# Three blocks of attention, gated convolution, mLSTM, normalisation and feed-forward layers

A Trainium2 kernel in Tile, and a series of changes to it. Each change is traced through the code, then its result is given.

The kernel runs a 1024 by 1024 activation through three blocks, keeping close to float32 accuracy in `mm3`, which takes each operand as a high and a low `F32R` part and issues three matmuls per product. `weight` loads 128 by 1024 weight tiles through two raw slots and four high and low slots, and `mmtile` hands out one-bank PSUM tiles under the tags `mm` (two slots), `mf` (one slot) and `tr` (two slots). In block 3, `na_pair` is a generator whose attention passes are the main stream of `weave`; side streams such as `conv_ln`, `zgate` and `conv_pw` advance to a target of `sum(c) / st[2]` steps per main step, in the order listed, and are run to their end afterwards. Intermediate rows go through DRAM tiles such as `z_d` and `y_d`. Dependencies between accesses of a tile follow the order in which the code issues them, and a slot passes on only after the accesses of its earlier tile.

## The inputs

The reference program's inputs, by name, type and shape:

~~~text
x: float32 [1, 1024, 1024]
norm_mix: float32 [1, 1024]
w_in: float32 [1, 1024, 4608]
att_rel_bias: float32 [1, 8, 257]
sgu_norm_gain: float32 [1, 512]
sgu_norm_bias: float32 [1, 512]
sgu_w: float32 [1, 4, 128, 128]
sgu_b: float32 [1, 4, 128]
w_br_att: float32 [1, 512, 1024]
w_br_sgu: float32 [1, 512, 1024]
b_gate: float32 [1, 2, 1024]
w_out: float32 [1, 1024, 1024]
norm_ffn: float32 [1, 1024]
w_ffn_in: float32 [1, 1024, 5632]
w_ffn_out: float32 [1, 2816, 1024]
norm_final: float32 [1024]
p_2: float32 [1, 1, 1024, 256]
w_in_2: float32 [1, 1024, 2832]
b_gate_2: float32 [1, 16]
conv_w_2: float32 [1, 5, 1024]
conv_b_2: float32 [1, 1024]
mlstm_norm_g_2: float32 [1, 512]
attn_sink_2: float32 [1, 8]
w_out_2: float32 [1, 1024, 1024]
ln1_g_2: float32 [1, 1024]
ln1_b_2: float32 [1, 1024]
w_ffn_in_2: float32 [1, 1024, 5632]
w_ffn_out_2: float32 [1, 2816, 1024]
ln2_g_2: float32 [1, 1024]
ln2_b_2: float32 [1, 1024]
w_ple_gate_2: float32 [1, 1024, 1024]
w_ple_proj_2: float32 [1, 256, 1024]
ln_g_3: float32 [1, 1024]
w_in_3: float32 [1, 1024, 3584]
b_in_3: float32 [1, 3584]
dw_w_3: float32 [1, 31, 512]
dw_b_3: float32 [1, 512]
cln_g_3: float32 [1, 512]
cln_b_3: float32 [1, 512]
pw_w_3: float32 [1, 512, 512]
pw_b_3: float32 [1, 512]
rpb_3: float32 [1, 8, 15, 31]
gn_conv_g_3: float32 [1, 512]
gn_att_g_3: float32 [1, 512]
w_out_3: float32 [1, 1024, 1024]
final_g_3: float32 [1024]
~~~

## The kernel

This version passes the check below. Parts that the changes do not touch are left out, as marked.

~~~python
import math
from contextlib import ExitStack
import numpy as np
import concourse.bass as bass
import concourse.tile as tile
from concourse import mybir
from concourse._compat import with_exitstack
F32 = mybir.dt.float32
F32R = mybir.dt.float32r
AF = mybir.ActivationFunctionType
ALU = mybir.AluOpType
AX = mybir.AxisListType
PSUM = bass.MemoryType.PSUM
DRAM = bass.MemoryType.DRAM
P = 128
S = 1024
D = 1024
NT = S // P
KD = D // P
HS = S // 2
F_TILES = 2816 // P
LAST = 4
BIG = 1e30
EPS = 1e-6
@with_exitstack
def kernel_body(ctx: ExitStack, tc: tile.TileContext, a, out, blocks=(1, 2, 3)):
# ... lines 27 to 32 left out
    def pool(name, bufs=1, space=None, side=None, c=ctx):
        kw = {} if space is None else {"space": space}
        if side:
            kw["side"] = side
        if space is not DRAM:
            kw["reuse_waits"] = "tile"
        return c.enter_context(tc.tile_pool(name=name, bufs=bufs, **kw))
    def f(ap):
        return ap.bitcast(F32)
    def row_bcast(src, n, off=0):
        return bass.AP(tensor=src.tensor, offset=src.offset + off, ap=[[0, P], [1, n]])
    const = pool("const")
    wp = pool("wp")
    ps = pool("ps", space=PSUM)
    dram = pool("dram", space=DRAM)
    sq_c = const.tile([P, 4, P], F32, name="sq_c")
    nc.scalar.dma_start(sq_c, a["squares"])
    ident = sq_c[:, 0]
    mhalf = const.tile([P, 1], F32, name="mhalf")
    nc.vector.memset(mhalf, -0.5)
    eps_c = const.tile([P, 1], F32, name="eps_c")
    nc.vector.memset(eps_c, EPS)
    cols = const.tile([P, a["cols"].shape[1]], F32, name="cols")
    nc.scalar.dma_start(cols, a["cols"])
    COL = a["col_at"]
    half = const.tile([P, COL["halved"]], F32, name="half")
    nc.vector.tensor_scalar(out=half, in0=cols[:, 0:COL["halved"]], scalar1=0.5, scalar2=None, op0=ALU.mult)
    def col(name, i, src=None):
        o = COL[name] + i
        return (cols if src is None else src)[:, o:o + 1]
    def weight(src, pl=wp, bufs=4):
        raw = wp.tile([P, 1024], F32, name="w_raw", tag="w_raw", bufs=2)
        nc.sync.dma_start(raw, src)
        hi = pl.tile([P, 1024], F32R, name="w_hi", tag="w_hi", bufs=bufs)
        lo = pl.tile([P, 1024], F32R, name="w_lo", tag="w_lo", bufs=bufs)
        nc.vector.tensor_copy(hi, raw)
        nc.gpsimd.tensor_tensor(out=lo, in0=raw, in1=f(hi), op=ALU.subtract)
        return hi, lo
    def mm3(out_, terms, start=True, stop=True):
        n = len(terms)
        for i, ((lh, ll), (rh, rl)) in enumerate(terms):
            mm(out_, lh, rh, start=start and i == 0, stop=False)
            mm(out_, lh, rl, start=False, stop=False)
            mm(out_, ll, rh, start=False, stop=stop and i == n - 1)
    lane, turn = ["any"], [0]
    def mmtile(tag=None, bufs=2, shape=(P, 512)):
        if tag is None:
            tag = lane[0]
            if tag == "any":
                turn[0] += 1
                tag = ("mm", "mf", "mm")[turn[0] % 3]
            bufs = {"mm": 2, "mf": 1, "co": 3}[tag]
            if tag == "co":
                return pl_s[0].tile(list(shape), F32, name=tag, tag=tag, bufs=bufs)
        return ps.tile(list(shape), F32, name=tag, tag=tag, bufs=bufs)
    class on:
        def __init__(self, name):
            self.name = name
        def __enter__(self):
            self.old, lane[0] = lane[0], self.name
        def __exit__(self, *_):
            lane[0] = self.old
    def kslice(w, k, n=P):
        return tuple(t[:, k * n:(k + 1) * n] for t in w)
    def xslice(x, k, c0, c1):
        return tuple(t[:, k, c0:c1] for t in x)
    def fm(w, xh, nk=KD, k0=0, pt=None, start=True, stop=True):
        pt = mmtile() if pt is None else pt
        mm3(pt, [(kslice(w, k0 + k), xslice(xh, k, 0, HS)) for k in range(nk)], start, stop)
        return pt
    def split(hi, lo, src, scale=1.0, bias=None, eng=nc.vector):
        if bias is None:
            act(out=hi, in_=src, func=AF.Copy, scale=scale)
            if scale == 1.0:
                eng.tensor_tensor(out=lo, in0=src, in1=f(hi), op=ALU.subtract)
            else:
                stt(out=lo, in0=src, scalar=scale, in1=f(hi), op0=ALU.mult, op1=ALU.subtract)
        else:
            act(out=hi, in_=src, func=AF.Identity, bias=bias)
            stt(out=lo, in0=src, scalar=bias, in1=f(hi), op0=ALU.add, op1=ALU.subtract)
    def rstd_of(pl, ssum, n, eps, tag="rstd"):
        r = pl.tile([P, 1], F32, name=tag, tag=tag, bufs=4)
        ts(out=r, in0=ssum, scalar1=1.0 / n, scalar2=eps, op0=ALU.mult, op1=ALU.add)
        nc.gpsimd.tensor_tensor(out=r, in0=r, in1=mhalf, op=ALU.pow)
        return r
    def to_fm(xn, x_fm, t, nk=KD):
        hi, lo = x_fm[t // 4]
        c0 = (t % 4) * P
        for g in range(0, nk, 4):
            pt = mmtile("tr", 2)
            for j in range(4):
                nc.tensor.transpose(pt[:, j * P:(j + 1) * P], xn[:, (g + j) * P:(g + j + 1) * P], ident)
            pv = pt.rearrange("p (a b) -> p a b", a=4)
            split(hi[:, g:g + 4, c0:c0 + P], lo[:, g:g + 4, c0:c0 + P], pv)
    def rms_rows(pl, xt, gain, dst, tag="junk"):
        junk = pl.tile([P, D], F32, name="junk", tag=tag, bufs=1)
        ssum = pl.tile([P, 1], F32, name="ssum", tag="ssum", bufs=4)
        act(out=junk, in_=xt, func=AF.Square, accum_out=ssum)
        r = rstd_of(pl, ssum, D, EPS)
        stt(out=dst, in0=xt, scalar=r, in1=gain, op0=ALU.mult, op1=ALU.mult)
    class Staged:
        def __init__(self, *stages):
            self.stages, self.at, self.items = stages, 0, []
        def __call__(self, *item):
            if item:
                self.items.append(item)
            for k in range(len(self.stages) - 1, -1, -1):
                if 0 <= self.at - k < len(self.items):
                    self.stages[k](*self.items[self.at - k])
            self.at += 1
        def flush(self):
            for _ in self.stages[1:]:
                self()
    class FM:
        def __init__(self, parts):
            self.at = [(p_, j) for p_ in parts for j in range(p_.shape[1])]
        def __getitem__(self, idx):
            p_, k, c = idx
            if isinstance(k, slice):
                part, j = self.at[k.start]
                return part[p_, j:j + k.stop - k.start, c]
            part, j = self.at[k]
            return part[p_, j, c]
    def four(t):
        return t.rearrange("p (k c) -> p k c", c=HS)
    def fm_half(unit, tag):
        return tuple(FM([four(unit(f"{tag}{j}{g}")) for g in range(2)]) for j in range(2))
    def units(pl, n, tag="unit"):
        def unit(name):
            return pl.tile([P, 2048], F32R, name=name, tag=tag, bufs=n)
        return unit
    def same(dst, src, hf):
        return dst[:, hf * HS:(hf + 1) * HS], src
    def to_grid(dst, src, hf):
        d = dst.rearrange("p (c r) -> p c r", r=16)[:, :, 8 * hf:8 * hf + 8]
        return d, src.rearrange("p (r c) -> p c r", r=8)
    def same_rev(dst, src, hf):
        return dst[:, (1 - hf) * HS:(2 - hf) * HS], src[:, ::-1]
    def to_grid_rev(dst, src, hf):
        d, s = to_grid(dst, src, 1 - hf)
        return d, s[:, ::-1, ::-1]
    def heads_q(dst, src, hf, bias=None, view=same, eng=nc.vector):
        for h in range(2):
            o = 64 * h
            hi, sv = view(dst[o:o + 64, h], src[o:o + 64], hf)
            lo, _ = view(dst[64 - o:128 - o, h], src[o:o + 64], hf)
            split(hi, lo, sv, bias=None if bias is None else bias[o:o + 64], eng=eng)
    def heads_k(dst, dlo, src, hf, bias=None, view=same, dup=False):
        for h in range(2):
            o = 64 * h
            b = None if bias is None else bias[o:o + 64]
            hi, sv = view(dst[o:o + 64, h], src[o:o + 64], hf)
            if b is None:
                act(out=hi, in_=sv, func=AF.Copy)
            else:
                act(out=hi, in_=sv, func=AF.Identity, bias=b)
            other = view(dst[64 - o:128 - o, h], src[o:o + 64], hf)[0]
            if dup:
                nc.scalar.copy(other, hi)
            else:
                nc.gpsimd.tensor_copy(other, hi)
            for q in range(2) if dup else (h,):
                d, _ = view(dlo[64 * q:64 * q + 64, h] if dup else dlo[o:o + 64], src[o:o + 64], hf)
                if b is None:
                    tt(out=d, in0=sv, in1=f(hi), op=ALU.subtract)
                else:
                    stt(out=d, in0=sv, scalar=b, in1=f(hi), op0=ALU.add, op1=ALU.subtract)
    def heads_v(dst, vt, nb=NT):
        for g in range(0, nb, 4):
            pt = mmtile("tr", 2)
            for j in range(4):
                nc.tensor.transpose(pt[:, j * P:(j + 1) * P], vt[:, (g + j) * P:(g + j + 1) * P], ident)
            pv = pt.rearrange("p (b h d) -> p h b d", b=4, h=2)
            split(dst[:, :, g:g + 4, 0:64], dst[:, :, g:g + 4, 64:128], pv)
    def attend(*args, **kw):
        for _ in attend_steps(*args, **kw):
            pass
    def attend_steps(pl, qs, qh, ks, kl, vs, bias_of, blocks_of, dst_of, smax=640, sink=None,
               act_norm=False, deep=False, rev=False):
        extra = 1 if sink is not None else 0
        for u in range(NT // 2):
            first = blocks_of(2 * u)[0]
            last = blocks_of(2 * u + 1)[1]
            nb = last - first
            if not act_norm:
                pth, ptl = (pl.tile([P, nb, 2 * P], F32R, name=n, tag=n, bufs=1) for n in ("pth", "ptl"))
            else:
                pth, ptl = (wp.tile([P, nb, 2 * P], F32R, name=n, tag=n, bufs=4) for n in ("w_hi", "w_lo"))
            for z in range(2):
                t = 2 * u + z
                b0, b1 = blocks_of(t)
                w = (b1 - b0) * P
                np_ = 2 if w > 512 else 1
                wn = w // np_
                sp = pl_s[0].tile([P, np_, 512], F32, name="sp", tag="sp", bufs=(3 if deep else 2) if smax < 512 else 1)
                c0 = (NT - 1 - t if rev else t) * P
                qa, qb = qs[:, c0:c0 + P], qh[:, c0:c0 + P]
                q0 = (1 - z if rev else z) * P
                for i in range(np_):
                    c0 = b0 * P + i * wn
                    mm(sp[:, i, :wn], qa, ks[:, c0:c0 + wn], start=True, stop=False)
                    mm(sp[:, i, :wn], qb, kl[:, c0:c0 + wn], start=False, stop=True)
                st = pl.tile([P, smax + extra], F32, name="st", tag="st", bufs=3 if act_norm else 2)
                nmax = pl.tile([P, 1], F32, name="nmax", tag="nmax", bufs=4)
# ... lines 237 to 243 left out
                ssum = pl.tile([P, 1], F32, name="ssum", tag="ssum", bufs=4)
# ... lines 245 to 259 left out
            pv = mmtile("mm", 2)[:, :2 * P] if deep else pl_s[0].tile([P, 2 * P], F32, name="pv", tag="pv", bufs=1)
# ... lines 261 to 269 left out
            part = pl.tile([64, 2 * P], F32, name="part", tag="part", bufs=1)
# ... lines 271 to 278 left out
    def ffn(pl, x_fm, acc, w_in, w_out, before_last, done, group=2):
        pend = None
        def up(fi):
            at = tuple(pl.tile([P, S], F32R, name=f"act_{j}", tag=f"act_{j}", bufs=4) for j in ("hi", "lo"))
            wg, wu = weight(w_in[fi]), weight(w_in[F_TILES + fi])
            for hf in range(2):
                g = fm(wg, x_fm[hf])
                u = fm(wu, x_fm[hf])
                sg = pl.tile([P, HS], F32, name="sg", tag="sg", bufs=1)
# ... lines 288 to 328 left out
    def block1(x_src, begin, finish):
# ... lines 330 to 332 left out
        def new_fm(tag):
            return [fm_half(unit, f"{tag}{hf}") for hf in range(2)]
# ... lines 335 to 337 left out
        attT = rp.tile([P, 4, S], F32, name="attT")
        with ExitStack() as c:
            np1 = pool("norm1", c=c)
            gain = np1.tile([P, D], F32, name="gain")
            for t in range(NT):
                xt = np1.tile([P, D], F32, name="xt", tag="xt", bufs=4)
                nc.sync.dma_start(xt, x_src[t * P:(t + 1) * P])
                if t == 0:
                    nc.scalar.dma_start(gain, row_bcast(a["norm_mix"], D))
                xn = np1.tile([P, D], F32, name="xn", tag="xn", bufs=2)
                rms_rows(np1, xt, gain, xn)
                to_fm(xn, x_fm, t)
        gates_d = dram.tile([16, P, S], F32, name="gates_d")
        with ExitStack() as c:
            ap_ = pool("att1", c=c)
            pl_s[0] = pool("s1", space=PSUM, c=c)
            lane[0] = "mm"
            for hp in range(4):
                wq, wk, wv = (weight(a["w_in"][j * 4 + hp]) for j in range(3))
# ... lines 357 to 359 left out
                kl = ap_.tile([P, S], F32R, name="kl", tag="kl", bufs=2)
                vt = ap_.tile([P, S], F32, name="vt", tag="vt", bufs=1)
# ... lines 362 to 368 left out
                for h in range(2):
                    hd = 2 * hp + h
                    bias = ap_.tile([P, 640], F32, name="bias", tag="bias", bufs=2)
                    nc.scalar.dma_start(bias, bass.AP(tensor=a["rel"].tensor, offset=a["rel"].offset + hd * 767,
# ... lines 373 to 375 left out
                    nc.vector.memset(bias[0:64, 0:64], -BIG)
                    def dst_of(u, src, hp=hp, h=h):
                        return attT[64 * h:64 * h + 64, hp, u * 256:(u + 1) * 256], src
                    attend(ap_, qs[:, h], qs[64 * h:64 * h + 64, h], ks[:, h], kl[64 * h:64 * h + 64],
                           vs[:, h], lambda t: bias[:, (4 - min(t, 4)) * P:],
                           lambda t: (max(0, t - 4), t + 1), dst_of, rev=True)
                for ci in ((0, 1, 2), (3, 4, 5, 6), (7, 8, 9, 10), (11, 12, 13, 14, 15))[hp]:
                    wg = weight(a["w_in"][16 + ci])
                    for hf in range(2):
                        with on("mf"):
                            pt = fm(wg, x_fm[hf])
                        go = ap_.tile([P, HS], F32, name="go", tag="go", bufs=2)
                        act(out=go, in_=pt, func=AF.Tanh, scale=0.5, bias=col("b_gate", ci, half))
                        nc.sync.dma_start(gates_d[ci, :, hf * HS:(hf + 1) * HS], go)
        lane[0] = "any"
        sgu_u = [tuple(unit(f"sgu{hf}{j}").rearrange("p (k c) -> p k c", k=4) for j in range(2)) for hf in range(2)]
        with ExitStack() as c:
            sp_ = pool("sgu", c=c)
            bs_b = sp_.tile([P, 512], F32, name="bs_b")
            nc.scalar.dma_start(bs_b, row_bcast(a["sgu_b"], 512))
            lg = sp_.tile([P, 512], F32, name="lg")
            nc.scalar.dma_start(lg, row_bcast(a["sgu_norm_gain"], 512))
            lb = sp_.tile([P, 512], F32, name="lb")
            nc.scalar.dma_start(lb, row_bcast(a["sgu_norm_bias"], 512))
            wsT = sp_.tile([P, 4, P], F32, name="wsT")
# ... lines 401 to 404 left out
            vln = sp_.tile([P, NT, 512], F32, name="vln")
            uT = sp_.tile([P, 4, S], F32, name="uT")
            wvs = [weight(a["w_vs"][j]) for j in range(4)]
            for t in range(NT):
# ... lines 409 to 411 left out
                layer_norm(sp_, v, v, 512, 1e-6, lg, lb)
            for ui in range(4):
                wu = weight(a["w_in"][12 + ui])
                for hf in range(2):
                    act(out=uT[:, ui, hf * HS:(hf + 1) * HS], in_=fm(wu, x_fm[hf]), func=AF.Gelu_apprx_tanh)
            for g in range(4):
                for hf in range(2):
                    pt = mmtile()
                    for j in range(4):
                        n = hf * 4 + j
                        mm(pt[:, j * P:(j + 1) * P], vln[:, n, g * P:(g + 1) * P], wsT[:, g], start=True, stop=True)
                    mx = sp_.tile([P, 4, P], F32, name="mx", tag="mx", bufs=2)
                    for j in range(4):
                        tt(out=mx[:, j], in0=pt[:, j * P:(j + 1) * P], in1=bs_b[:, g * P:(g + 1) * P], op=ALU.add)
                    mf = mx.rearrange("p a b -> p (a b)")
                    tt(out=mf, in0=mf, in1=uT[:, g, hf * HS:(hf + 1) * HS], op=ALU.mult)
                    split(sgu_u[hf][0][:, g], sgu_u[hf][1][:, g], mf)
        mg = new_fm("mg")
        with ExitStack() as c:
            bp = pool("br", c=c)
            att_u = [tuple(bp.tile([P, 4, HS], F32R, name=f"att{hf}{j}") for j in range(2)) for hf in range(2)]
# ... lines 433 to 437 left out
            for ci in range(8):
                w = weight(a["w_br"][ci])
                for hf in range(2):
                    gs = []
                    for b in range(2):
                        g = bp.tile([P, HS], F32, name="gt", tag="gt", bufs=4)
# ... lines 444 to 454 left out
        h = [hp_.tile([P, D], F32, name=f"h{t}") for t in range(NT)]
        h_fm = new_fm("h1")
        with ExitStack() as c:
            np1 = pool("norm2", c=c)
            gain = np1.tile([P, D], F32, name="gain")
# ... lines 460 to 463 left out
            def norm(t):
                xns[t] = np1.tile([P, D], F32, name="xn", tag="xn", bufs=2)
                rms_rows(np1, h[t], gain, xns[t])
# ... lines 467 to 477 left out
        def before_last():
            mo.close()
            nxt.append(begin())
            np1 = pool("norm3", c=mp)
            gain = np1.tile([P, D], F32, name="gain")
            nc.scalar.dma_start(gain, row_bcast(a["norm_final"], D))
            nxt.append((np1, gain))
# ... lines 485 to 491 left out
    def layer_norm(pl, src, dst, n, eps, g, b):
        nch = (n + 511) // 512
        st = pl.tile([P, nch, 6], F32, name="bn_st", tag="bn_st", bufs=3)
        for i in range(nch):
            nc.vector.bn_stats(out=st[:, i], in_=src[:, i * 512:(i + 1) * 512])
        mv = pl.tile([P, 2], F32, name="bn_mv", tag="bn_mv", bufs=4)
# ... lines 498 to 503 left out
    ALPHA = 2.0 ** 0.25
    x2_d = dram.tile([S, D], F32, name="x2_d")
    def begin2():
        st = ExitStack()
        unit = units(pool("m2", c=st), 8)
        return st, [fm_half(unit, f"x2{hf}") for hf in range(2)]
    def finish1(t, ht, nxt, pl):
        nc.sync.dma_start(x2_d[t * P:(t + 1) * P], ht)
        to_fm(ht, nxt[1], t)
    mix_d = dram.tile([4, P, S], F32, name="mix_d")
    pj_d = [dram.tile([P, S], F32, name=f"pj_d{j}") for j in range(6)]
    pp_d = dram.tile([2, NT, P, HS], F32, name="pp_d")
    rows_d = dram.tile([2, 8, S], F32, name="rows_d")
    dec_d = dram.tile([8, 8], F32, name="dec_d")
    late = []
    def flush():
        while late:
            nc.sync.dma_start(*late.pop(0))
    def gqa(unit, unitb, h):
        with ExitStack() as c:
            gp = pool("gqa", c=c)
            pl_s[0] = pool("s2", space=PSUM, c=c)
            far = gp.tile([P, 384], F32, name="far")
            nc.scalar.dma_start(far, a["far"])
            sink = gp.tile([P, 8], F32, name="sink")
            nc.scalar.dma_start(sink, row_bcast(a["attn_sink_2"], 8))
            ts(out=sink, in0=sink, scalar1=-1.0, scalar2=None, op0=ALU.mult)
            def staged(src):
                r = wp.tile([P, S], F32, name="w_raw", tag="w_raw", bufs=2)
                nc.sync.dma_start(r, src)
                return r
            def halves(x):
                return [x[:, hf * HS:(hf + 1) * HS] for hf in range(2)]
# ... lines 537 to 542 left out
            def load_q(hp):
                qs = two(gp.tile([P, 2048], F32R, name="qs", tag="qs", bufs=1) if hp % 2 else unitb("qs"))
                for hf, v in enumerate(halves(staged(pj_d[2 + hp]))):
                    heads_q(qs, v, hf, eng=nc.gpsimd if hp else nc.vector)
                return qs
# ... lines 548 to 553 left out
            for hp in range(4):
                aT = gp.tile([P, S], F32, name="aT", tag="aT", bufs=2)
                for hh in range(2):
                    hd = 2 * hp + hh
                    kv = hd // 4
                    bias = gp.tile([P, 384], F32, name="bias", tag="bias", bufs=2)
                    nc.gpsimd.tensor_scalar(out=bias, in0=far, scalar1=-(2.0 ** (2 - hd)), scalar2=None, op0=ALU.mult)
                    def bias_of(t):
                        return bias[:, (P if t == 0 else 0):(256 if t == NT - 1 else 384)]
                    def dst_of(u, src, aT=aT, hh=hh):
                        return aT[64 * hh:64 * hh + 64, u * 256:(u + 1) * 256], src
                    attend(gp, qs[:, hh], qs[64 * hh:64 * hh + 64, hh], ks[:, kv], kl[64 * hh:64 * hh + 64, kv],
# ... lines 566 to 582 left out
    def ple_proj(pl):
        p = [weight(a["p_2"][k]) for k in range(2)]
        for n in range(2):
            w = weight(a["w_ple_proj_2"][n, 0])
            for t in range(NT):
                pt = mmtile()
                mm3(pt, [(kslice(x, t), kslice(w, k, 512)) for k, x in enumerate(p)])
                o = pl.tile([P, HS], F32, name="pj", tag="pj", bufs=2)
                act(out=o, in_=pt, func=AF.Copy)
                nc.scalar.dma_start(pp_d[n, t], o)
    def mlstm(x_fm):
        rs = ExitStack()
        lc = pool("mcols", side="right", c=rs)
        acols = lc.tile([P, NT, 2, 4], F32, name="acols")
        wacols = lc.tile([P, NT, 2, 4], F32, name="wacols")
        emcols = lc.tile([P, NT, 2, 4], F32, name="emcols")
        dec = lc.tile([P, 2, 4, NT], F32, name="dec")
        KS = 128.0 ** -0.5
        with ExitStack() as c:
            rp = pool("rows", c=c)
            def row(name):
                return rp.tile([64, S], F32, name=name)
# ... lines 605 to 620 left out
            def scan(o, d0, d1, op0, op1):
                sc = nc.vector.tensor_tensor_scan
                sc(out=o[0:4], data0=d0[0:4], data1=d1[0:4], initial=0.0, op0=op0, op1=op1)
                r = slice(None, None, -1)
                sc(out=o[32:36, r], data0=d0[32:36, r], data1=d1[32:36, r], initial=0.0, op0=op0, op1=op1)
# ... lines 626 to 631 left out
            mp_ = rp.tile([64, NT], F32, name="mp_")
            ml = rp.tile([64, NT], F32, name="ml")
# ... lines 634 to 638 left out
            nc.vector.tensor_copy(ml[32:64], M3[32:64, :, 0])
            def to_cols(dst, src):
                pt = mmtile("tr", 2)
                for ci in range(NT):
                    nc.tensor.transpose(pt[:, ci * 64:(ci + 1) * 64], src[:, ci * P:(ci + 1) * P], ident[0:64, 0:64])
                nc.vector.tensor_copy(dst, pt.rearrange("p (c d r) -> p c d r", c=NT, d=2)[:, :, :, 0:4])
            def bc(x):
                return x.unsqueeze(2).to_broadcast([64, NT, P])
# ... lines 647 to 668 left out
        for tag, n, bufs in (("xp", S + 4, 2), ("qk", S, 3), ("th", S, 1), ("kw0", S, 1), ("kw1", S, 1)):
            lp.tile([P, n], F32, name=tag, tag=tag, bufs=bufs)
        vt = lp.tile([P, NT, 4, V1], F32, name="vt")
# ... lines 672 to 677 left out
        for h in range(4):
            qk = []
            for j in (h, 4 + h):
                w = weight(a["w_in_2"][j])
                xp = lp.tile([P, S + 4], F32, name="xp", tag="xp", bufs=2)
# ... lines 683 to 686 left out
                y = lp.tile([P, S], F32, name="qk", tag="qk", bufs=3)
                th = lp.tile([P, S], F32, name="th", tag="th", bufs=1)
# ... lines 689 to 698 left out
            st = [lp.tile([P, NT, V1], F32, name=f"st{d}", tag=f"st{d}") for d in range(2)]
            W = [lp.tile([P, S], F32, name=f"W{d}", tag=f"W{d}") for d in range(2)]
            qw = [lp.tile([P, S], F32, name=f"qw{d}", tag=f"qw{d}") for d in range(2)]
            kw = [lp.tile([P, S], F32, name=f"kw{d}", tag=f"kw{d}") for d in range(2)]
            hm = lp.tile([P, NT, P], F32, name="hm", tag="hm", bufs=1)
# ... lines 704 to 743 left out
            for d in range(2):
                zero = 0 if d == 0 else NT - 1
                for c0 in range(0, NT, 3):
# ... lines 747 to 754 left out
                    dn = lp.tile([P, 3], F32, name="dn", tag="dn", bufs=4)
# ... lines 756 to 761 left out
                    else:
                        h2 = lp.tile([P, 3, P], F32, name="h2", tag="h2", bufs=1)
# ... lines 764 to 766 left out
            so = lp.tile([P, S], F32, name="so", tag="so", bufs=2)
# ... lines 768 to 772 left out
            mv = lp.tile([P, NT, 2], F32, name="mv", tag="mv")
            rs_ = lp.tile([P, NT], F32, name="rs_", tag="rs_")
            for ci in range(NT):
                bs = lp.tile([P, 6], F32, name="bs", tag="bs", bufs=2)
# ... lines 777 to 783 left out
            hT = lp.tile([P, S], F32, name="hT", tag="hT", bufs=2)
# ... lines 785 to 792 left out
            for j in ((0, 1), (2,), (3,), (4, 5))[h]:
                w = weight(a["w_in_2"][(12, 13, 8, 9, 10, 11)[j]])
                for hf in range(2):
                    pj = lp.tile([P, HS], F32, name="pj", tag="pj", bufs=2)
# ... lines 797 to 803 left out
    def load_fm(r, src, nk, eng=nc.vector):
        for k in range(nk):
            for hf in range(2):
                hi, lo = (x[:, k, 0:HS] for x in r[hf])
                nc.sync.dma_start(f(lo), src[k][:, hf * HS:(hf + 1) * HS])
                act(out=hi, in_=f(lo), func=AF.Copy)
                eng.tensor_tensor(out=lo, in0=f(lo), in1=f(hi), op=ALU.subtract)
    def block2(x2, begin, finish):
# ... lines 812 to 819 left out
        h = [hp_.tile([P, D], F32, name=f"h{t}") for t in range(NT)]
        mix = gqa(unit, unitb, h)
        x_fm = [fm_half(u, "y2") for u in (unitb, unit)]
        with ExitStack() as c:
            np_ = pool("ln1", c=c)
            g, b = (np_.tile([P, D], F32, name=n) for n in ("lng", "lnb"))
# ... lines 826 to 828 left out
            def rows(t):
                for n, ws in enumerate(wss):
                    pt = tm(mix, t, ws)
                    hh = h[t][:, n * 512:(n + 1) * 512]
                    tt(out=hh, in0=hh, in1=pt, op=ALU.add)
            def cols_of(t):
                to_fm(h[t], x_fm, t)
                act(out=h[t], in_=h[t], func=AF.Copy, scale=ALPHA)
# ... lines 837 to 841 left out
        def before_last():
            mo.close()
            nxt.append(begin())
            np_ = pool("ln2", c=hs)
            g, b = (np_.tile([P, D], F32, name=n) for n in ("lng", "lnb"))
            nc.scalar.dma_start(g, row_bcast(a["ln2_g_2"], D))
            nc.scalar.dma_start(b, row_bcast(a["ln2_b_2"], D))
            nxt.append((np_, g, b))
        with ExitStack() as c:
            pp = pool("ple", c=c)
            for n in range(2):
                ws = [weight(a["w_ple_gate_2"][n, j]) for j in range(4)]
                for t in range(NT):
                    pb = pp.tile([P, HS], F32, name="pb", tag="pb", bufs=4)
                    nc.sync.dma_start(pb, pp_d[n, t])
                    pa = tm(x_fm, t, ws)
                    sg = pp.tile([P, HS], F32, name="sg", tag="sg", bufs=2)
# ... lines 859 to 869 left out
    x3_d = dram.tile([S, D], F32, name="x3_d")
    y_d = dram.tile([KD, P, S], F32, name="y_d")
    z_d = dram.tile([KD, P, S], F32, name="z_d")
    cv_d = dram.tile([4, P, S], F32, name="cv_d")
    rpb_d = dram.tile([8, 16, 31 * 16], F32, name="rpb_d")
    g3, xn3 = [None], {}
    def begin3():
        st = ExitStack()
        unit = units(pool("m4", c=st), 8)
        return st, [fm_half(unit, f"x3{hf}") for hf in range(2)]
    def finish2(t, ht, nxt, pl):
        if t == 0:
            g3[0] = pl.tile([P, D], F32, name="g3")
            nc.scalar.dma_start(g3[0], row_bcast(a["ln_g_3"], D))
        nc.sync.dma_start(x3_d[t * P:(t + 1) * P], ht)
        xn3[t] = pl.tile([P, D], F32, name="xn", tag="xn", bufs=3)
        rms_rows(pl, ht, g3[0], xn3[t])
    def finish2_fm(t, ht, nxt, pl):
        to_fm(xn3.pop(t), nxt[1], t)
    def group_norm_gate(pl, vs, gains, zd, yd, tag="sq"):
        z = pl.tile([P, 2, HS], F32, name="z", tag="z", bufs=1)
        nc.scalar.dma_start(z, zd)
        r = pl.tile([P, 2, HS], F32, name="gr", tag="gr", bufs=1)
        for i, v in enumerate(vs):
            sq = pl.tile([P, HS], F32, name="sq", tag=tag, bufs=1)
            act(out=sq, in_=v, func=AF.Square)
            pt = mmtile()
            mm(pt, sq_c[:, 1], sq, start=True, stop=True)
            nc.vector.tensor_copy(r[:, i], pt)
        yield 1
        act(out=r, in_=r, func=AF.Ln, scale=1.0 / 64, bias=eps_c)
        act(out=r, in_=r, func=AF.Exp, scale=-0.5)
        for i, v in enumerate(vs):
            th = pl.tile([P, HS], F32, name="sq", tag=tag, bufs=1)
            act(out=th, in_=z[:, i], func=AF.Tanh, scale=0.5)
            stt(out=z[:, i], in0=th, scalar=1.0, in1=z[:, i], op0=ALU.add, op1=ALU.mult)
            stt(out=r[:, i], in0=v, scalar=gains[i], in1=r[:, i], op0=ALU.mult, op1=ALU.mult)
        if yd is None:
            tt(out=r, in0=r, in1=z, op=ALU.mult)
        else:
            nc.gpsimd.tensor_tensor(out=r, in0=r, in1=z, op=ALU.mult)
            nc.sync.dma_start(yd, r)
        return r
    def block3(x3, begin, finish):
        x_st, x_fm = x3
        w3 = a["w_in_3"]
        TAP, PAD = 31, 15
        POOL_TAPS = 10
# ... lines 918 to 921 left out
        nas, us = ExitStack(), ExitStack()
        np_ = pool("na", side="right", c=nas)
        pl_s[0] = pool("s3", space=PSUM, c=nas)
        mask = np_.tile([P, 768], F32, name="mask")
        nc.scalar.dma_start(mask, a["na_mask"])
        cp = pool("conv", side="right", c=us)
        def glu(i):
            wb, wa = weight(w3[4 + i]), weight(w3[i])
            u = cp.tile([P, S + 2 * PAD], F32, name="u", tag="u", bufs=2)
            nc.gpsimd.memset(u[:, 0:PAD], 0.0)
            nc.gpsimd.memset(u[:, S + PAD:], 0.0)
            for hf in range(2):
                sg = cp.tile([P, HS], F32, name="sg", tag="sg", bufs=1)
# ... lines 935 to 940 left out
        def dwconv(i, u):
            y = cp.tile([P, S], F32, name="cy", tag="cy", bufs=2)
            y2 = cp.tile([P, S], F32, name="y2", tag="y2")
            for k in range(TAP):
# ... lines 945 to 952 left out
                else:
                    pr = cp.tile([P, S], F32, name="pr", tag="pr", bufs=1)
# ... lines 955 to 958 left out
        def conv_ln(cp2, n_fm, hf):
            n_fm.extend(cp2.tile([P, 4, HS], F32R, name=f"cn{j}", tag=f"cn{j}") for j in range(2))
            for t in range(4):
                cv = cp2.tile([P, 4, P], F32, name="cv", tag="cv", bufs=2)
                c0 = (4 * hf + t) * P
                nc.scalar.dma_start(cv, cv_d[:, :, c0:c0 + P].rearrange("i p c -> p i c"))
                pt = mmtile()
                for i in range(4):
                    nc.tensor.transpose(pt[:, i * P:(i + 1) * P], cv[:, i], ident)
                xn = cp2.tile([P, 512], F32, name="xn", tag="xn", bufs=2)
                layer_norm(cp2, pt, xn, 512, EPS, None, None)
                pt = mmtile()
                for i in range(4):
                    nc.tensor.transpose(pt[:, i * P:(i + 1) * P], xn[:, i * P:(i + 1) * P], ident)
                sl = cp2.tile([P, 4, P], F32, name="sl", tag="sl", bufs=1)
                for i in range(4):
                    act(out=sl[:, i], in_=pt[:, i * P:(i + 1) * P], func=AF.Identity, scale=col("cln_g_3", i),
                        bias=col("cln_b_3", i))
                sl = sl.rearrange("p i c -> p (i c)")
                act(out=xn, in_=sl, func=AF.Tanh, scale=0.5)
                stt(out=sl, in0=xn, scalar=1.0, in1=sl, op0=ALU.add, op1=ALU.mult)
                hi, lo = (x[:, :, t * P:(t + 1) * P] for x in n_fm)
                split(hi, lo, sl.rearrange("p (i c) -> p i c", i=4), scale=0.5)
                yield 1
        def conv_pw(cp2, n_fm, hf):
            late = None
            c = slice(hf * HS, (hf + 1) * HS)
            for i in range(0, 4, 2):
                wpw = weight(a["pw_w"][i // 2])
                vs = []
                for j in range(2):
                    pv = fm(wpw, n_fm, nk=4, k0=4 * j)
                    v = cp2.tile([P, HS], F32, name="v", tag=("cv", "xn")[i // 2], bufs=2)
                    act(out=v, in_=pv, func=AF.Identity, bias=col("pw_b_3", i + j))
                    vs.append(v)
                    yield 1
                if late:
                    yield from late
                late = group_norm_gate(cp2, vs, [col("gn_conv_g_3", i + j, half) for j in range(2)],
                                       z_d[i:i + 2, :, c].rearrange("k p c -> p k c"),
                                       y_d[i:i + 2, :, c].rearrange("k p c -> p k c"), "sl")
            yield from late
        def zgate(pl, i):
            j = 8 + i if i < 4 else 20 + i
            wz = weight(w3[j])
            for hf in range(2):
                zr = pl.tile([P, HS], F32, name="zr", tag="zr", bufs=2)
                act(out=zr, in_=fm(wz, x_fm[hf]), func=AF.Identity, bias=col("b_in_3", j))
                nc.sync.dma_start(z_d[i, :, hf * HS:(hf + 1) * HS], zr)
                yield 1
        pend = []
        def na_pair(hp):
            wq, wk, wv = (weight(w3[j * 4 + hp]) for j in (3, 4, 5))
            qs = np_.tile([P, 2, S], F32R, name="qs", tag="qs", bufs=1)
            ks = np_.tile([P, 2, S], F32R, name="ks", tag="ks", bufs=1)
            kl = np_.tile([P, S], F32R, name="kl", tag="kl", bufs=1)
            vs = np_.tile([P, 2, NT, P], F32R, name="vs", tag="vs", bufs=1)
            vt = np_.tile([P, S], F32, name="vt", tag="vt", bufs=1)
            for hf in range(2):
                heads_q(qs, fm(wq, x_fm[hf]), hf, col("b_in_3", 12 + hp), to_grid_rev)
            for hf in range(2):
                heads_k(ks, kl, fm(wk, x_fm[hf]), hf, col("b_in_3", 16 + hp), to_grid)
            if pend:
                for _ in na_gate(*pend.pop()):
                    pass
            for hf in range(2):
                d, sv = to_grid(vt, fm(wv, x_fm[hf]), hf)
                act(out=d, in_=sv, func=AF.Identity, bias=col("b_in_3", 20 + hp))
            heads_v(vs, vt)
            yield "in"
            aT = np_.tile([P, S], F32, name="aT", tag="vt", bufs=1)
            for h in range(2):
                hd = 2 * hp + h
                hk = np_.tile([P, 384], F32, name="hk", tag="hk", bufs=1)
                nc.scalar.dma_start(hk, bass.AP(tensor=rpb_d.tensor, offset=rpb_d.offset + hd * 16 * 496,
                                                ap=[[16, 8], [496, 16], [1, 384]]))
                bias = np_.tile([P, 768], F32, name="bias", tag="bias", bufs=1)
                for j in range(2):
                    sl = slice(384 * j, 384 * (j + 1))
                    stt(out=bias[:, sl], in0=hk, scalar=8.0, in1=mask[:, sl], op0=ALU.mult, op1=ALU.add)
                def bias_of(t):
                    o = 0 if t in (0, NT - 1) else 384
                    return bias[:, o + (P if t == 0 else 0):o + (256 if t == NT - 1 else 384)]
                def dst_of(u, src, aT=aT, h=h):
                    o = aT[64 * h:64 * h + 64].rearrange("p (r c) -> p c r", c=64)[:, 16 * u:16 * u + 16]
                    return o, src.rearrange("p (c r) -> p c r", r=16)
                yield from attend_steps(np_, qs[:, h], qs[64 * h:64 * h + 64, h], ks[:, h], kl[64 * h:64 * h + 64], vs[:, h],
                                        bias_of, lambda t: (max(0, t - 1), min(NT, t + 2)), dst_of, smax=384, rev=True)
            pend.append((hp, aT))
        def na_gate(hp, aT, last=None):
            r = yield from group_norm_gate(
                np_, [aT[:, hf * HS:(hf + 1) * HS] for hf in range(2)], [col("gn_att_g_3", hp, half)] * 2,
                z_d[4 + hp].rearrange("p (k c) -> p k c", k=2),
                None if last else y_d[4 + hp].rearrange("p (k c) -> p k c", k=2))
            if last:
                for hf in range(2):
                    split(last[hf][0][:, 0], last[hf][1][:, 0], r[:, hf])
        def weave(main, *streams):
            left = [[st[0], [g for g, _ in st[1]], 0, sum(c for _, c in st[1]) / st[2]] for st in streams]
            def steps(st, upto):
                while st[1] and (upto is None or st[2] < upto):
                    with on(st[0]):
                        if next(st[1][0], None) is None:
                            st[1].pop(0)
                        else:
                            st[2] += 1
            for i, _ in enumerate(main):
                for st in left:
                    steps(st, st[3] * (i + 1))
            for st in left:
                steps(st, None)
        def conv_in(i):
            u = yield from glu(i)
            dwconv(i, u)
        lane[0] = "mm"
        for i in range(2):
            weave((), ("mf", [(conv_in(i), 2)], 1))
        p0 = na_pair(0)
        next(p0)
        weave(p0, ("mf", [(conv_in(2), 2), (conv_in(3), 2), (zgate(np_, 4), 2), (zgate(np_, 0), 2)], 8))
        us.close()
        with ExitStack() as c:
            cp2 = pool("conv2", side="right", c=c)
            n_fm = [[], []]
            p1 = na_pair(1)
            next(p1)
            weave(p1, ("mf", [(conv_ln(cp2, n_fm[0], 0), 4)], 4),
                  ("mm", [(zgate(np_, i), 2) for i in (5, 1, 2, 3)] + [(conv_pw(cp2, n_fm[0], 0), 6)], 8))
            p2 = na_pair(2)
            next(p2)
            weave(p2, ("mf", [(conv_ln(cp2, n_fm[1], 1), 4)], 4),
                  ("mm", [(zgate(np_, i), 2) for i in (6, 7)] + [(conv_pw(cp2, n_fm[1], 1), 6)], 8))
            p3 = na_pair(3)
            next(p3)
        x_st.close()
        with ExitStack() as c:
            yp = pool("y3", c=c)
            unit = units(yp, 4)
            sev = [yp.tile([P, 3, HS], F32R, name="y3", tag="y3", bufs=4) for _ in range(4)]
            last = [[yp.tile([P, 1, HS], F32R, name="y7", tag="y7", bufs=4) for j in range(2)] for hf in range(2)]
            y_fm = [tuple(FM([four(unit("y3a")), sev[2 * hf + j], last[hf][j]]) for j in range(2)) for hf in range(2)]
            load_fm(y_fm, y_d, KD - 1)
            h = [yp.tile([P, D], F32, name=f"h{t}") for t in range(NT)]
            for t in range(NT):
                nc.scalar.dma_start(h[t], x3_d[t * P:(t + 1) * P])
            def w_out(t, n, ws, **kw):
                hh = h[t][:, n * 512:(n + 1) * 512]
                tt(out=hh, in0=hh, in1=tm(y_fm, t, ws, **kw), op=ALU.add)
            def known():
                for n in range(2):
                    ws = [weight(a["w_out_3"][n, j]) for j in range(3)]
                    for t in range(NT):
                        w_out(t, n, ws)
                        yield 1
            weave(p3, ("any", [(known(), 16)], 8))
            lane[0] = "any"
            for _ in na_gate(*pend.pop(), last):
                pass
            g = np_.tile([P, D], F32, name="fg", tag="qs", bufs=1)
            nc.scalar.dma_start(g, row_bcast(a["final_g_3"], D))
            ws = [weight(a["w_out_3"][n, 3]) for n in range(2)]
            for t in range(NT):
                for n in range(2):
                    w_out(t, n, ws[n:n + 1], k0=6)
                rms_rows(np_, h[t], g, h[t], "ks")
                finish[0](t, h[t])
        nas.close()
    def to_out(t, ht, *_):
        nc.sync.dma_start(out[t * P:(t + 1) * P], ht)
    def start(nxt, finish):
        with tc.tile_pool(name="xin", bufs=2) as pl:
            for t in range(NT):
                xt = pl.tile([P, D], F32, name="xt")
                nc.sync.dma_start(xt, a["x"][t * P:(t + 1) * P])
                for fn in finish:
                    fn(t, xt, nxt, pl)
        return nxt
# ... lines 1136 to 1145 left out
def _fm(w):
    k, n = w.shape
    return w.reshape(k // P, P, n // P, P).transpose(2, 1, 0, 3).reshape(n // P, P, k)
def _tm(w):
    k, n = w.shape
    return w.reshape(k // 256, 2, P, n // 512, 512).transpose(3, 0, 2, 1, 4).reshape(n // 512, k // 256, P, 1024)
def _colv(v):
    return v.reshape(-1, P).T
# ... lines 1154 to 1221 left out
_NAMES = ["squares", "cols", "x", "norm_mix", "w_in", "w_vs", "rel", "sgu_norm_gain", "sgu_norm_bias", "sgu_wT", "sgu_b",
# ... lines 1223 to 1226 left out
def kernel(**inputs):
# ... lines 1228 to 1233 left out
    for name in _NAMES:
        v = data[name]
        arrays[f"in_{name}_dram"] = v
        args[name] = nc.dram_tensor(f"in_{name}_dram", v.shape, mybir.dt.from_np(v.dtype), kind="ExternalInput").ap()
    out = nc.dram_tensor("out_0_dram", (S, D), F32, kind="ExternalOutput").ap()
# ... lines 1239 to 1243 left out
~~~

## The check

Each version is built for the chip and then run in the instruction-level simulator with its race detector on. The run must end, and the outputs must be finite and agree with the reference within bounds. A version can fail by a data race (a PSUM bank conflict among them), a semaphore race, a deadlock, NaN or inf, wrong values, a read of memory that it has not written, or a refusal by the build. The simulator fills memory that was never written with NaN and refuses most reads of bytes that still belong to an earlier tile. Tile gives a tile its slot at its first write; tiles of one tag take their slots in the order in which the code first writes them, while other ready work may be reordered; a deadlock over slots is found when the kernel is built.

## Change 1, to the kernel above

~~~diff
--- before.py
+++ after.py
@@ -1082,12 +1082,12 @@
             n_fm = [[], []]
             p1 = na_pair(1)
             next(p1)
-            weave(p1, ("mf", [(conv_ln(cp2, n_fm[0], 0), 4)], 4),
-                  ("mm", [(zgate(np_, i), 2) for i in (5, 1, 2, 3)] + [(conv_pw(cp2, n_fm[0], 0), 6)], 8))
+            weave(p1, ("mm", [(zgate(np_, i), 2) for i in (5, 1, 2, 3)] + [(conv_pw(cp2, n_fm[0], 0), 6)], 8),
+                  ("mf", [(conv_ln(cp2, n_fm[0], 0), 4)], 5))
             p2 = na_pair(2)
             next(p2)
-            weave(p2, ("mf", [(conv_ln(cp2, n_fm[1], 1), 4)], 4),
-                  ("mm", [(zgate(np_, i), 2) for i in (6, 7)] + [(conv_pw(cp2, n_fm[1], 1), 6)], 8))
+            weave(p2, ("mm", [(zgate(np_, i), 2) for i in (6, 7)] + [(conv_pw(cp2, n_fm[1], 1), 6)], 8),
+                  ("mf", [(conv_ln(cp2, n_fm[1], 1), 4)], 4))
             p3 = na_pair(3)
             next(p3)
         x_st.close()
~~~

In the weaves over `p1` and `p2`, the "mm" stream of `zgate` and `conv_pw` is now listed before the "mf" stream of `conv_ln`, whose divisor in the first weave becomes 5. Two things are to be checked: whether all four column blocks of `n_fm` are written before `conv_pw` first reads them in each weave, and whether `cv`, `xn` and `sl` slots pass between `conv_ln` and `conv_pw` without a cycle.

`weave` calls `steps` on each stream in list order, with the target rate × (i + 1). Over `p1` the "mm" rate is 14 / 8 = 1.75 and the "mf" rate 4 / 5 = 0.8. Eight `zgate` yields come first, so `conv_pw` starts with the ninth "mm" step, at i = 4; "mf" made its fourth step at i = 3, where its target is 3.2. `n_fm[0]` is complete.

Over `p2` the rates are 10 / 8 = 1.25 and 4 / 4 = 1, and four `zgate` yields come first. After i = 2 the streams have made four and three steps. At i = 3 the "mm" target is 5 and "mm" runs first, so `conv_pw` begins. Its `fm` reads `xslice(x, k, 0, HS)`, columns 0 to 511, while `conv_ln` has split only columns 0 to 383. `mm3` reads the high part first: `cn0` has one slot, whose columns 384 to 511 still hold the first weave's tile.

As for `cv`, `xn` and `sl`, `conv_ln` holds none across a yield, and when its last step over `p2` asks for `cv`, `conv_pw` holds only one of the two slots, so no cycle forms. The matmul reads stale columns.

Verdict: it reads memory that it has not written, or goes out of bounds.

Result: the version read memory that it had not written, or went out of bounds.

~~~text
RuntimeError: Attempt to read data for sbuf tensor cn0_23306 (id: 2468) accessed memory that's potentially conflicting with
  - cn0_22213 (line 960, id: 2303)
~~~

## Change 2, to the kernel above

~~~diff
--- before.py
+++ after.py
@@ -893,7 +893,7 @@
         for i, v in enumerate(vs):
             sq = pl.tile([P, HS], F32, name="sq", tag=tag, bufs=1)
             act(out=sq, in_=v, func=AF.Square)
-            pt = mmtile()
+            pt = mmtile("mf", 1)
             mm(pt, sq_c[:, 1], sq, start=True, stop=True)
             nc.vector.tensor_copy(r[:, i], pt)
         yield 1
@@ -1013,7 +1013,7 @@
             ks = np_.tile([P, 2, S], F32R, name="ks", tag="ks", bufs=1)
             kl = np_.tile([P, S], F32R, name="kl", tag="kl", bufs=1)
             vs = np_.tile([P, 2, NT, P], F32R, name="vs", tag="vs", bufs=1)
-            vt = np_.tile([P, S], F32, name="vt", tag="vt", bufs=1)
+            vt = np_.tile([P, S], F32, name="vt", tag="pth", bufs=1)
             for hf in range(2):
                 heads_q(qs, fm(wq, x_fm[hf]), hf, col("b_in_3", 12 + hp), to_grid_rev)
             for hf in range(2):
~~~

The change gives the PSUM tile in `group_norm_gate` the explicit tag `mf` with one buffer, and moves `vt` in `na_pair` to the tag `pth`. Two things are to be checked: whether `vt` and the `pth` tiles of `attend_steps` hold their one slot in turn, each released before the next first write, and whether every holder of the single `mf` slot is read out before the next needs it.

`vt` is 1024 floats, 4096 bytes per partition. With `blocks_of` giving `max(0, t - 1)` to `min(NT, t + 2)`, `pth` has `nb` of 3 or 4, at most 4 × 256 floats, also 4096 bytes, so the slot does not grow. `heads_v(vs, vt)` issues the last reads of `vt` before `yield "in"`, and `attend_steps` takes its first `pth` after that. `pth` is local to that generator, and `weave` exhausts the pair before the next `na_pair` is made. Every holder's reads are therefore issued before the next first write. `aT` alone remains under `vt`; `na_gate` reads it before the next pair's attention writes its own.

`mmtile("mf", 1)` asks for the bank that the "mf" lane already uses with one buffer. In `group_norm_gate` each `pt` is copied out by `nc.vector.tensor_copy(r[:, i], pt)` before the next is taken. `conv_ln` reads its first `pt` inside `layer_norm` and its second by `act` into `sl`, both before its yield; `zgate` reads by `act` before its yield. The `conv_in` streams end with the weave over `p0`, before any gate. In the lane "any", `w_out` reads its tile in the `tt` that adds it to `hh`. No holder waits on a later one.

Verdict: it passes the check.

Result: the version passed the check.

## Change 3, to the kernel above

~~~diff
--- before.py
+++ after.py
@@ -1083,7 +1083,7 @@
             p1 = na_pair(1)
             next(p1)
             weave(p1, ("mf", [(conv_ln(cp2, n_fm[0], 0), 4)], 4),
-                  ("mm", [(zgate(np_, i), 2) for i in (5, 1, 2, 3)] + [(conv_pw(cp2, n_fm[0], 0), 6)], 8))
+                  ("mm", [(zgate(np_, i), 2) for i in (5, 0, 1, 2, 3)] + [(conv_pw(cp2, n_fm[0], 0), 6)], 8))
             p2 = na_pair(2)
             next(p2)
             weave(p2, ("mf", [(conv_ln(cp2, n_fm[1], 1), 4)], 4),
~~~

The change adds `zgate(np_, 0)` to the "mm" stream woven with `p1`, while the weave over `p0` keeps its own call. Two things are to be checked: whether both writes of `z_d[0]` carry the same values and land before `group_norm_gate` reads that row, and whether `conv_ln` has filled `n_fm[0]` before `conv_pw` reads it at the new stream pace.

Both calls run `zgate(np_, 0)` with j = 8: the weight `w3[8]`, the input `x_fm` and the bias `col("b_in_3", 8)`. `x_fm` stays in place until `x_st.close()`, after the weave over `p2`. The lanes differ only in which PSUM bank holds the product, so the two writes of each half of `z_d[0]` carry the same values. The second pair of writes is issued in the "mm" list ahead of `conv_pw`, because `steps` pops a generator only when it is exhausted. `nc.scalar.dma_start(z, zd)` in `group_norm_gate` comes later in that list, and the dependency on the DRAM tile `z_d` makes it wait for both.

The "mm" stream now counts 10 + 6 = 16, which over 8 is two steps per main step. `conv_pw` begins with the eleventh step, at i = 5, where the target is 12. The "mf" stream is listed first and makes one step per main step, so `conv_ln` has split its fourth block by i = 3. The run-out after the loop also takes "mf" first. All 512 columns of `n_fm[0]` are written before `fm` reads them.

Verdict: it passes the check.

Result: the version passed the check.

## Change 4, to the kernel above

~~~diff
--- before.py
+++ after.py
@@ -886,30 +886,35 @@
         rms_rows(pl, ht, g3[0], xn3[t])
     def finish2_fm(t, ht, nxt, pl):
         to_fm(xn3.pop(t), nxt[1], t)
-    def group_norm_gate(pl, vs, gains, zd, yd, tag="sq"):
-        z = pl.tile([P, 2, HS], F32, name="z", tag="z", bufs=1)
-        nc.scalar.dma_start(z, zd)
-        r = pl.tile([P, 2, HS], F32, name="gr", tag="gr", bufs=1)
-        for i, v in enumerate(vs):
+    def group_norm_gate(pl, items, tag="sq"):
+        rs, zs = [], []
+        for v, hf, k, gain, dst in items:
             sq = pl.tile([P, HS], F32, name="sq", tag=tag, bufs=1)
             act(out=sq, in_=v, func=AF.Square)
             pt = mmtile()
             mm(pt, sq_c[:, 1], sq, start=True, stop=True)
-            nc.vector.tensor_copy(r[:, i], pt)
-        yield 1
-        act(out=r, in_=r, func=AF.Ln, scale=1.0 / 64, bias=eps_c)
-        act(out=r, in_=r, func=AF.Exp, scale=-0.5)
-        for i, v in enumerate(vs):
+            z = pl.tile([P, HS], F32, name="z", tag="z", bufs=2)
+            nc.scalar.dma_start(z, z_d[k, :, hf * HS:(hf + 1) * HS])
+            r = pl.tile([P, HS], F32, name="gr", tag="gr", bufs=2)
+            nc.vector.tensor_copy(r, pt)
+            rs.append(r)
+            zs.append(z)
+        for r in rs:
+            act(out=r, in_=r, func=AF.Ln, scale=1.0 / 64, bias=eps_c)
+        for r in rs:
+            act(out=r, in_=r, func=AF.Exp, scale=-0.5)
+        for z in zs:
             th = pl.tile([P, HS], F32, name="sq", tag=tag, bufs=1)
-            act(out=th, in_=z[:, i], func=AF.Tanh, scale=0.5)
-            stt(out=z[:, i], in0=th, scalar=1.0, in1=z[:, i], op0=ALU.add, op1=ALU.mult)
-            stt(out=r[:, i], in0=v, scalar=gains[i], in1=r[:, i], op0=ALU.mult, op1=ALU.mult)
-        if yd is None:
-            tt(out=r, in0=r, in1=z, op=ALU.mult)
-        else:
-            nc.gpsimd.tensor_tensor(out=r, in0=r, in1=z, op=ALU.mult)
-            nc.sync.dma_start(yd, r)
-        return r
+            act(out=th, in_=z, func=AF.Tanh, scale=0.5)
+            stt(out=z, in0=th, scalar=1.0, in1=z, op0=ALU.add, op1=ALU.mult)
+        for (v, hf, k, gain, dst), r, z in zip(items, rs, zs):
+            stt(out=r, in0=v, scalar=gain, in1=r, op0=ALU.mult, op1=ALU.mult)
+            if dst is None:
+                nc.gpsimd.tensor_tensor(out=r, in0=r, in1=z, op=ALU.mult)
+                nc.sync.dma_start(y_d[k, :, hf * HS:(hf + 1) * HS], r)
+            else:
+                tt(out=r, in0=r, in1=z, op=ALU.mult)
+                split(dst[0], dst[1], r)
     def block3(x3, begin, finish):
         x_st, x_fm = x3
         w3 = a["w_in_3"]
@@ -981,23 +986,16 @@
                 split(hi, lo, sl.rearrange("p (i c) -> p i c", i=4), scale=0.5)
                 yield 1
         def conv_pw(cp2, n_fm, hf):
-            late = None
-            c = slice(hf * HS, (hf + 1) * HS)
             for i in range(0, 4, 2):
                 wpw = weight(a["pw_w"][i // 2])
-                vs = []
+                items = []
                 for j in range(2):
                     pv = fm(wpw, n_fm, nk=4, k0=4 * j)
                     v = cp2.tile([P, HS], F32, name="v", tag=("cv", "xn")[i // 2], bufs=2)
                     act(out=v, in_=pv, func=AF.Identity, bias=col("pw_b_3", i + j))
-                    vs.append(v)
+                    items.append((v, hf, i + j, col("gn_conv_g_3", i + j, half), None))
                     yield 1
-                if late:
-                    yield from late
-                late = group_norm_gate(cp2, vs, [col("gn_conv_g_3", i + j, half) for j in range(2)],
-                                       z_d[i:i + 2, :, c].rearrange("k p c -> p k c"),
-                                       y_d[i:i + 2, :, c].rearrange("k p c -> p k c"), "sl")
-            yield from late
+                group_norm_gate(cp2, items, "sl")
         def zgate(pl, i):
             j = 8 + i if i < 4 else 20 + i
             wz = weight(w3[j])
@@ -1019,8 +1017,7 @@
             for hf in range(2):
                 heads_k(ks, kl, fm(wk, x_fm[hf]), hf, col("b_in_3", 16 + hp), to_grid)
             if pend:
-                for _ in na_gate(*pend.pop()):
-                    pass
+                na_gate(*pend.pop(), None)
             for hf in range(2):
                 d, sv = to_grid(vt, fm(wv, x_fm[hf]), hf)
                 act(out=d, in_=sv, func=AF.Identity, bias=col("b_in_3", 20 + hp))
@@ -1045,14 +1042,9 @@
                 yield from attend_steps(np_, qs[:, h], qs[64 * h:64 * h + 64, h], ks[:, h], kl[64 * h:64 * h + 64], vs[:, h],
                                         bias_of, lambda t: (max(0, t - 1), min(NT, t + 2)), dst_of, smax=384, rev=True)
             pend.append((hp, aT))
-        def na_gate(hp, aT, last=None):
-            r = yield from group_norm_gate(
-                np_, [aT[:, hf * HS:(hf + 1) * HS] for hf in range(2)], [col("gn_att_g_3", hp, half)] * 2,
-                z_d[4 + hp].rearrange("p (k c) -> p k c", k=2),
-                None if last else y_d[4 + hp].rearrange("p (k c) -> p k c", k=2))
-            if last:
-                for hf in range(2):
-                    split(last[hf][0][:, 0], last[hf][1][:, 0], r[:, hf])
+        def na_gate(hp, aT, last):
+            group_norm_gate(np_, [(aT[:, hf * HS:(hf + 1) * HS], hf, 4 + hp, col("gn_att_g_3", hp, half),
+                                   [x[:, 0] for x in last[hf]] if last else None) for hf in range(2)])
         def weave(main, *streams):
             left = [[st[0], [g for g, _ in st[1]], 0, sum(c for _, c in st[1]) / st[2]] for st in streams]
             def steps(st, upto):
@@ -1082,12 +1074,12 @@
             n_fm = [[], []]
             p1 = na_pair(1)
             next(p1)
-            weave(p1, ("mf", [(conv_ln(cp2, n_fm[0], 0), 4)], 4),
-                  ("mm", [(zgate(np_, i), 2) for i in (5, 1, 2, 3)] + [(conv_pw(cp2, n_fm[0], 0), 6)], 8))
+            weave(p1, ("mm", [(zgate(np_, i), 2) for i in (5, 1, 2, 3)] + [(conv_pw(cp2, n_fm[0], 0), 4)], 8),
+                  ("mf", [(conv_ln(cp2, n_fm[0], 0), 4)], 5))
             p2 = na_pair(2)
             next(p2)
-            weave(p2, ("mf", [(conv_ln(cp2, n_fm[1], 1), 4)], 4),
-                  ("mm", [(zgate(np_, i), 2) for i in (6, 7)] + [(conv_pw(cp2, n_fm[1], 1), 6)], 8))
+            weave(p2, ("mm", [(zgate(np_, i), 2) for i in (6, 7)] + [(conv_pw(cp2, n_fm[1], 1), 4)], 8),
+                  ("mf", [(conv_ln(cp2, n_fm[1], 1), 4)], 4))
             p3 = na_pair(3)
             next(p3)
         x_st.close()
@@ -1112,8 +1104,7 @@
                         yield 1
             weave(p3, ("any", [(known(), 16)], 8))
             lane[0] = "any"
-            for _ in na_gate(*pend.pop(), last):
-                pass
+            na_gate(*pend.pop(), last)
             g = np_.tile([P, D], F32, name="fg", tag="qs", bufs=1)
             nc.scalar.dma_start(g, row_bcast(a["final_g_3"], D))
             ws = [weight(a["w_out_3"][n, 3]) for n in range(2)]
~~~

The change rewrites `group_norm_gate` as a plain function over per-half items, adapts `conv_pw` and `na_gate`, and reorders and repaces the streams woven with `p1` and `p2`. Two things are to be checked: whether `conv_ln` has written all of `n_fm` before the first `fm` of `conv_pw` in each weave, and whether the `z`, `gr` and `sq` slots suffice for the tiles held across the item loops.

Over `p1`, "mm" counts 8 + 4 = 12, or 1.5 per main step, and "mf" 0.8; the pair steps through two heads of `NT // 2` = 4 passes. `conv_pw` begins with the ninth "mm" step, at i = 5, and `conv_ln` made its fourth at i = 3. Over `p2` both rates are 1. At i = 3 "mm" has made only its four `zgate` steps and "mf" its four; `conv_pw` begins at i = 4. In both weaves all 512 columns are split before the first `fm`.

Each call receives two items. It writes two `z` and two `gr` tiles, and each tag has two slots, so both are held across all the loops without a third request. The next call's first writes follow the last readers, the product with `z` and either the `y_d` transfer or `split`. `sq` has one slot: each square is read by its `mm` before the next is written, and each `th` by its `stt`. In `conv_pw` that tag is `sl`, which `conv_ln` finished with before `conv_pw` began. Two halves of 2 KiB take the room of the former 4 KiB tiles.

Verdict: it passes the check.

Result: the version passed the check.

## Change 5, on top of change 2

~~~diff
--- before.py
+++ after.py
@@ -1075,7 +1075,7 @@
             weave((), ("mf", [(conv_in(i), 2)], 1))
         p0 = na_pair(0)
         next(p0)
-        weave(p0, ("mf", [(conv_in(2), 2), (conv_in(3), 2), (zgate(np_, 4), 2), (zgate(np_, 0), 2)], 8))
+        weave(p0, ("mf", [(conv_in(2), 2), (conv_in(3), 2), (zgate(np_, 4), 2)], 8))
         us.close()
         with ExitStack() as c:
             cp2 = pool("conv2", side="right", c=c)
@@ -1083,7 +1083,7 @@
             p1 = na_pair(1)
             next(p1)
             weave(p1, ("mf", [(conv_ln(cp2, n_fm[0], 0), 4)], 4),
-                  ("mm", [(zgate(np_, i), 2) for i in (5, 1, 2, 3)] + [(conv_pw(cp2, n_fm[0], 0), 6)], 8))
+                  ("mm", [(zgate(np_, i), 2) for i in (5, 0, 1, 2, 3)] + [(conv_pw(cp2, n_fm[0], 0), 6)], 8))
             p2 = na_pair(2)
             next(p2)
             weave(p2, ("mf", [(conv_ln(cp2, n_fm[1], 1), 4)], 4),
@@ -1110,10 +1110,11 @@
                     for t in range(NT):
                         w_out(t, n, ws)
                         yield 1
-            weave(p3, ("any", [(known(), 16)], 8))
+            def p3_gate():
+                yield from p3
+                yield from na_gate(*pend.pop(), last)
+            weave(p3_gate(), ("any", [(known(), 16)], 11))
             lane[0] = "any"
-            for _ in na_gate(*pend.pop(), last):
-                pass
             g = np_.tile([P, D], F32, name="fg", tag="qs", bufs=1)
             nc.scalar.dma_start(g, row_bcast(a["final_g_3"], D))
             ws = [weight(a["w_out_3"][n, 3]) for n in range(2)]
~~~

The change moves `zgate(np_, 0)` from the weave over `p0` to that over `p1`, and runs the last `na_gate` inside the woven main stream through `p3_gate`. Two things are to be checked: whether `z_d[0]` is fully written before `conv_pw` gates with it, and whether `pend` and `last` are filled before `na_gate` and the final `w_out` calls respectively use them.

In the list woven with `p1`, `zgate(np_, 0)` is the second generator and `conv_pw` the last; `steps` moves on only when a generator is exhausted. Both halves of `z_d[0]` are thus issued as "mm" steps 3 and 4, and `conv_pw` starts with step 11. Its gate loads `z_d[i:i + 2, :, c]` with `nc.scalar.dma_start(z, zd)`, ordered after those writes by the dependency on `z_d`. At 16 / 8 = 2 per main step, step 11 falls at i = 5, after the four `conv_ln` steps at one per main step. No gate before this weave reads row 0: the one in `na_pair(1)` reads `z_d[4]`, which the weave over `p0` still writes.

`yield from p3` returns only when the generator ends, and its last statement is `pend.append((hp, aT))`. `na_pair(3)` had popped the previous entry in its preamble, so `pend.pop()` finds exactly pair 3. `na_gate` yields once and then splits into `last`; `weave` must resume it to its end before the main loop stops. The `w_out` calls with `k0=6` stand after the weave, so `last` is filled by then. `weave` also runs `known` out.

Verdict: it passes the check.

Result: the version passed the check.

## Change 6, on top of change 4

~~~diff
--- before.py
+++ after.py
@@ -1067,7 +1067,7 @@
             weave((), ("mf", [(conv_in(i), 2)], 1))
         p0 = na_pair(0)
         next(p0)
-        weave(p0, ("mf", [(conv_in(2), 2), (conv_in(3), 2), (zgate(np_, 4), 2), (zgate(np_, 0), 2)], 8))
+        weave(p0, ("mf", [(conv_in(2), 2), (conv_in(3), 2), (zgate(np_, 4), 2)], 8))
         us.close()
         with ExitStack() as c:
             cp2 = pool("conv2", side="right", c=c)
~~~

The change removes `zgate(np_, 0)` from the stream woven with `p0`, leaving the two `conv_in` streams and `zgate(np_, 4)`. Two things are to be checked: whether `conv_in` has finished with the `conv` pool before `us.close()`, and whether every row of `z_d` that `group_norm_gate` loads has been written by some `zgate` call.

The weave over `p0` now lists `conv_in(2)`, `conv_in(3)` and `zgate(np_, 4)`. After the main loop `weave` calls `steps(st, None)`, which resumes each generator until it is exhausted and popped. Both `conv_in` streams have therefore issued all their work before `us.close()`, and the `conv` pool is not left early.

`zgate` is what fills `z_d`, one row per call. The calls left are 4 over `p0`, then 5, 1, 2 and 3 over `p1`, then 6 and 7 over `p2`. That is seven of the `KD` = 8 rows; row 0 has no writer. The first gate, in the preamble of `na_pair(1)`, loads k = 4 + 0, which is written.

Then `conv_pw(cp2, n_fm[0], 0)` builds its first items with i = 0 and j = 0 and 1. For the first of them `group_norm_gate` issues `nc.scalar.dma_start(z, z_d[k, :, hf * HS:(hf + 1) * HS])` with k = 0 and hf = 0. All 128 by 512 elements of that source were never written, so the load brings in nothing but the NaN fill. 

Verdict: it produces NaN or inf.

Result: the version produced NaN or inf.

~~~text
NonfiniteError: z_d_89 has 65536 nan elements, 100%
~~~

## Change 7, on top of change 4

~~~diff
--- before.py
+++ after.py
@@ -1074,12 +1074,12 @@
             n_fm = [[], []]
             p1 = na_pair(1)
             next(p1)
-            weave(p1, ("mm", [(zgate(np_, i), 2) for i in (5, 1, 2, 3)] + [(conv_pw(cp2, n_fm[0], 0), 4)], 8),
-                  ("mf", [(conv_ln(cp2, n_fm[0], 0), 4)], 5))
+            weave(p1, ("mf", [(conv_ln(cp2, n_fm[0], 0), 4)], 4),
+                  ("mm", [(zgate(np_, i), 2) for i in (5, 0, 1, 2, 3)] + [(conv_pw(cp2, n_fm[0], 0), 6)], 8))
             p2 = na_pair(2)
             next(p2)
-            weave(p2, ("mm", [(zgate(np_, i), 2) for i in (6, 7)] + [(conv_pw(cp2, n_fm[1], 1), 4)], 8),
-                  ("mf", [(conv_ln(cp2, n_fm[1], 1), 4)], 4))
+            weave(p2, ("mf", [(conv_ln(cp2, n_fm[1], 1), 4)], 4),
+                  ("mm", [(zgate(np_, i), 2) for i in (6, 7)] + [(conv_pw(cp2, n_fm[1], 1), 6)], 8))
             p3 = na_pair(3)
             next(p3)
         x_st.close()
~~~

The change lists `conv_ln` before the "mm" stream in the weaves over `p1` and `p2`, counts `conv_pw` as 6, and adds `zgate(np_, 0)` to the first. Two things are to be checked: whether `n_fm` is complete before `conv_pw` first reads it at the resulting pace, and whether both writes of `z_d[0]` agree and precede its load in `group_norm_gate`.

Over `p1` the "mf" stream comes first at 4 / 4 = 1 step per main step, and "mm" counts 10 + 6 = 16, or 2. `conv_pw` begins with "mm" step 11, at i = 5, after `conv_ln` made its fourth step at i = 3. Over `p2` "mm" runs at 10 / 8 = 1.25, with four `zgate` yields first. At i = 3 its target is 5, so the fifth step, the first of `conv_pw`, falls in that round; "mf" is listed first and makes its fourth step just before it. The split of columns 384 to 511 is therefore issued ahead of the `fm` that reads them. `conv_pw` yields only four times here; a count of 6 raises the pace and nothing else, since an exhausted generator is popped.

Both `zgate(np_, 0)` calls multiply `w3[8]` with the same `x_fm`, open until `x_st.close()`, and add `col("b_in_3", 8)`, so they write equal values. The second stands before `conv_pw` in one list. The load of `z_d[k, :, hf * HS:(hf + 1) * HS]` is issued after both and depends on them through the tile `z_d`.

Verdict: it passes the check.

Result: the version passed the check.

## Change 8, to the kernel above

~~~diff
--- before.py
+++ after.py
@@ -1110,10 +1110,11 @@
                     for t in range(NT):
                         w_out(t, n, ws)
                         yield 1
-            weave(p3, ("any", [(known(), 16)], 8))
+            def p3_gate():
+                yield from p3
+                yield from na_gate(*pend.pop(), last)
+            weave(p3_gate(), ("any", [(known(), 16)], 11))
             lane[0] = "any"
-            for _ in na_gate(*pend.pop(), last):
-                pass
             g = np_.tile([P, D], F32, name="fg", tag="qs", bufs=1)
             nc.scalar.dma_start(g, row_bcast(a["final_g_3"], D))
             ws = [weight(a["w_out_3"][n, 3]) for n in range(2)]
~~~

The change runs the last `na_gate` inside the main stream of the final weave through `p3_gate`, with `known` paced by 11 instead of 8. Two things are to be checked: whether `p3` has appended its `aT` to `pend` before `pend.pop()` is evaluated, and whether PSUM tiles that `group_norm_gate` and `known` take in their lanes are released without a cycle.

`p3_gate` is a generator, so `pend.pop()` is evaluated only when control passes `yield from p3`. That happens when `na_pair(3)` has run its last statement, `pend.append((hp, aT))`. Its preamble had already popped pair 2, so one entry is there, with the `aT` just filled. The gate's single yield gives the main stream one more step, and `weave` resumes it until the `split` into `last` is issued. The `w_out` calls with `k0=6` come after the weave.

The main stream runs outside `on`, with `lane[0]` at "mm", so `group_norm_gate` takes its two `pt` tiles from the two `mm` slots. Each is read by `nc.vector.tensor_copy(r[:, i], pt)` before the next is taken, and none is held over the yield. A step of `known` consumes its PSUM tile in the same `tt` that adds it to `hh`, before its own yield. Every holder's reads thus precede the next request in the code, and no slot waits on a later one. The divisor 11 only spreads the 16 steps; what remains is run out by `steps(st, None)`.

Verdict: it passes the check.

Result: the version passed the check.
